# A change to a kernel

A Trainium2 kernel in raw Bass. Each change is traced through the code before it is run; then its result is given, and at the end why.

## The inputs

From the reference program:

~~~python
D_MODEL = 1024
BATCH = 1
SEQ = 256
DEPTH = 2
DEC_BATCH = 8
DEC_SEQ = 4
PAST_LEN = 2048
PAGE_SIZE = 128
N_MIXERS = 2
N_SSM_LAYERS = (DEPTH + 1) // 2
N_NSA_LAYERS = DEPTH // 2
MIX_WIDTH = D_MODEL
N_MEM = 256
MEM_HEADS = 4
MEM_HEAD_DIM = 64
MEM_WIDTH = MEM_HEADS * MEM_HEAD_DIM
SSM_WIDTH = MIX_WIDTH - MEM_WIDTH
SSM_GROUP = 16
SSM_GROUPS = SSM_WIDTH // SSM_GROUP
SSM_STATE = 64
DT_MIN = 1e-3
DT_MAX = 1e-1
NSA_HEAD_DIM = 64
NSA_HEADS = (MIX_WIDTH - MEM_WIDTH) // NSA_HEAD_DIM
NSA_KV_HEADS = 3
NSA_GROUP = NSA_HEADS // NSA_KV_HEADS
NSA_WIDTH = NSA_HEADS * NSA_HEAD_DIM
NSA_KV_WIDTH = NSA_KV_HEADS * 2 * NSA_HEAD_DIM
CMP_BLOCK = 32
CMP_STRIDE = 16
CMP_HIDDEN = 2 * NSA_HEAD_DIM
SEL_BLOCK = 64
SEL_TOP = 16
WINDOW = 512
SLC_Q_BLOCK = 32
WIN_Q_BLOCK = 128
SSM_IN = SSM_WIDTH + MEM_WIDTH
NSA_IN = NSA_WIDTH + 3 * NSA_KV_WIDTH + 3 * NSA_HEADS + MEM_WIDTH
D_FF = -(-8 * D_MODEL // (3 * 256)) * 256
RMS_EPS = 1e-6
NEG = -1e30
BIG = 1e30
~~~

The reference program's inputs, by name, type and shape:

~~~text
x_prompt: float32 [1, 256, 1024]
x_sample: float32 [8, 4, 1024]
mem_prompt: float32 [1, 256, 1024]
state_ssm_re: float32 [1, 8, 48, 64]
state_ssm_im: float32 [1, 8, 48, 64]
cache_cmp_kv: float32 [1, 160, 128, 3, 2, 64]
cache_slc_kv: float32 [1, 160, 128, 3, 2, 64]
cache_win_kv: float32 [1, 8, 512, 3, 2, 64]
cache_mem_kv: float32 [2, 8, 256, 4, 2, 64]
page_table: int32 [8, 16]
norm_mix_pre: float32 [2, 1024]
norm_mix_post: float32 [2, 1024]
norm_ffn_pre: float32 [2, 1024]
norm_ffn_post: float32 [2, 1024]
w_out: float32 [2, 1024, 1024]
w_mem_kv: float32 [2, 1024, 512]
w_ffn_in: float32 [2, 1024, 5632]
w_ffn_out: float32 [2, 2816, 1024]
ssm_w_in: float32 [1, 1024, 1024]
ssm_a_re: float32 [1, 48, 64]
ssm_a_im: float32 [1, 48, 64]
ssm_log_dt: float32 [1, 48]
ssm_b_re: float32 [1, 48, 64, 16]
ssm_b_im: float32 [1, 48, 64, 16]
ssm_c_re: float32 [1, 48, 16, 64]
ssm_c_im: float32 [1, 48, 16, 64]
ssm_d: float32 [1, 768]
ssm_w_glu: float32 [1, 768, 768]
ssm_b_glu: float32 [1, 768]
nsa_w_in: float32 [1, 1024, 2212]
nsa_cmp_pe: float32 [1, 32, 2, 64]
nsa_cmp_w1: float32 [1, 32, 2, 64, 128]
nsa_cmp_b1: float32 [1, 2, 128]
nsa_cmp_w2: float32 [1, 2, 128, 64]
~~~

## The kernel

This version passes the check below. Parts that the changes do not touch are left out, as marked.

~~~python
from contextlib import ExitStack
import concourse.bass as bass
from concourse import mybir
import numpy as np
F32 = mybir.dt.float32
I32 = mybir.dt.int32
ALU = mybir.AluOpType
ACT = mybir.ActivationFunctionType
AX_X = mybir.AxisListType.X
SP, POOL = mybir.EngineType.SP, mybir.EngineType.Pool
P = 128
D = 1024
KC = D // P
TP = 256
B = 8
TS = 4
T = TP + B * TS
FF = 2816
FC = FF // P
# ... lines 20 to 22 left out
SEG = 64
NSEG = TP // SEG
OCT = 8
NO = SC // OCT
H = 3
G = 4
PAGE = 128
NPG = 16
PG_STEP = 4
PAST = NPG * PAGE
NCMP = PAST // 16 - 1
NCP = TP // 16 - 1
WIN = 512
# ... lines 36 to 41 stand in the diff
SEQ_TAB = 2 * np.pi
N_MEM_SLAB, N_IN_SLAB, N_GLU_SLAB, N_OUT_SLAB, N_NSA_SLAB = 2, 4, 3, 4, 9
FI, FO = FC, 2 * KC
C1 = {"ident": (0, 128), "ones": (128, 256), "tau": (256, 320), "halfpi": (320, 321), "eps": (321, 322)}
C1N = 322
_c2 = [("causal", 384), ("cmask_d", 30), ("cmask_m", 30), ("cmp_d", NCMP), ("win_d", WIN), ("new_d", 32),
       ("slope", 3), ("gsel", 4), ("same", 128), ("earlier", 33 * 33), ("spread", 128)]
C2, _at = {}, 0
# ... lines 50 to 60 left out
class Banks:
# ... lines 62 to 69 left out
        trips, per, full0, free0 = self.loop
# ... lines 71 to 75 left out
    def fill(self, pe, key, b, i=None):
        per = self.loop[1][b] if self.loop else 0
        before = self.n_free[b]
        if self.loop:
            pe.wait_ge(self.free[b], i * per + before)
        elif before:
            pe.wait_ge(self.free[b], before)
        self.n_full[b] += 1
        self.n_free[b] += 1
        self.uses[key] = (b, self.n_full[b], per, before)
    def filled(self, ins, key):
        ins.then_inc(self.full[self.uses[key][0]], 1)
    def _value(self, v, per, i):
        return v if not per or i is None else i * per + v
    def take(self, eng, key, i=None):
        b, v, per, _ = self.uses[key]
        eng.wait_ge(self.full[b], self._value(v, per, i))
    def give(self, ins, key):
        ins.then_inc(self.free[self.uses[key][0]], 1)
    def wait_given(self, eng, key, i=None):
        b, _, per, before = self.uses[key]
        eng.wait_ge(self.free[b], self._value(before + 1, per, i))
    def wait_former(self, eng, key, i=None):
        b, _, per, before = self.uses[key]
# ... lines 100 to 109 left out
        i, per, n0 = self.lp
# ... lines 111 to 113 left out
    def tick(self, ins):
        ins.then_inc(self.sem, 1)
        self.n += 1
# ... lines 117 to 121 left out
    def step(self, ins):
        self.tick(ins)
        self.sync()
def trunk_kernel(nc, x_in, mem_in, cst1_in, cst2_in, slcd_in, prm_in, bmat_in, cmat_in, w8_in, wglu_in, wfi_in, wfo_in,
# ... lines 126 to 128 left out
    with ctx:
# ... lines 130 to 136 left out
        M_ = sb("mixed", KC * T)
        HID = sb("hidden", FC * T)
        W_ = sb("slabs", SLOTS * SLAB)
        AR = sb("arena", 12288)
        KV = sb("cmp_kv", 4 * H * NCMP + B * H * 64)
        U = sb("phase", 8704)
# ... lines 143 to 149 left out
        X = X_[:, :].rearrange("p (k t) -> p k t", t=T)
        Hn = Hn_[:, :].rearrange("p (k t) -> p k t", t=T)
        Z = Z_[:, :].rearrange("p (k t) -> p k t", t=T)
        M = M_[:, :].rearrange("p (k t) -> p k t", t=T)
        HD = HID[:, :].rearrange("p (k t) -> p k t", t=T)
# ... lines 155 to 158 left out
        def c2(name):
            a, b = C2[name]
            return XT[:, a:b]
# ... lines 162 to 164 left out
        ident, ones = c1("ident"), c1("ones")
# ... lines 166 to 171 left out
        QMB = AR[:, 9728:10752].rearrange("p (c b r) -> p c b r", c=2, b=B)
        MP = [AR[:, 10752 + 512 * j:11264 + 512 * j].rearrange("p (t n) -> p t n", t=2) for j in range(2)]
        MPT = AR[:, 11776:12288]
        PG = [AR[:, 6144 * s:6144 * s + 6144].rearrange("p (g c h s) -> p g c h s", g=NPG, c=16, h=H) for s in range(2)]
        BT = [HID[:, 3072 * r:3072 * r + 3072].rearrange("p (c n) -> p c n", n=P) for r in range(2)]
        R0 = Z_[:, 8 * T:8 * T + SC * SEG]
        R0S = Z_[:, 8 * T + SC * SEG:8 * T + SC * SEG + SC * B * TS]
        BX = [KV[:, 768 * r:768 * r + 768].rearrange("p (c j) -> p c j", j=32) for r in range(3)]
        BIN = [XT[:, 768 * r:768 * r + 768].rearrange("p (c j) -> p c j", j=32) for r in range(2)]
        W1S = U[:, 0:4096].rearrange("p (c a j f) -> p c a j f", c=2, a=2, j=8)
        COS = U[:, 4096:5632].rearrange("p (c t) -> p c t", t=SEG)
        SIN = U[:, 5632:7168].rearrange("p (c t) -> p c t", t=SEG)
        CM = [U[:, 7168 + 768 * r:7936 + 768 * r].rearrange("p (c j) -> p c j", j=32) for r in range(2)]
# ... lines 185 to 188 left out
        KCT = KV[:, 0:4 * H * NCMP].rearrange("p (b n) -> p b n", b=4)
        VC = KV[:, 4 * H * NCMP:].rearrange("p (b n) -> p b n", b=B)
        HCMP = [sb("cmp_hidden", H * NCMP)[:, :], XT[:, 2048:2048 + H * NCMP]]
        W1P = U[:, 0:4096].rearrange("p (a j f) -> p a j f", a=2, j=16)
        PTC = HID[:, 0:3072].rearrange("p (g q) -> p g q", q=TP)
        SU = [HID[:, 3072 + 768 * r:3840 + 768 * r].rearrange("p (g n) -> p g n", g=2) for r in range(2)]
        KD = HID[:, 4608:6144].rearrange("p (j n) -> p j n", n=TP)
# ... lines 196 to 201 left out
        MISC = HCMP[0]
        GP = MISC[:, 0:72].rearrange("p (t n) -> p t n", t=2)
        GS = MISC[:, 72:108]
        GR = MISC[:, 108:117]
        CMX, CSM = MISC[:, 120:144], MISC[:, 144:168]
        NM, RS, RW = [STAT[:, 80:84], STAT[:, 84:88]], [STAT[:, 88:92], STAT[:, 92:96]], MISC[:, 168:172]
        IMP = MISC[:, 180:279].rearrange("p (h j) -> p h j", h=H)
        MS = MISC[:, 279:378].rearrange("p (h j) -> p h j", h=H)
        NS, SS = STAT[:, 60:69], STAT[:, 69:78]
        QBD = U[:, 8288:8672].rearrange("p (b h r) -> p b h r", b=4, h=H)
        Q0 = Hn_[:, 384:768].rearrange("p (h r) -> p h r", h=H)
        VN = Hn_[:, 768:1152].rearrange("p (j e) -> p j e", e=64)
        PC = Hn_[:, 1152:1536].rearrange("p (h n) -> p h n", h=H)
        PTN = Hn_[:, 1536:1920]
        PCT = Hn_[:, 1920:2304]
        GT = HID[:, 6200:6236].rearrange("p (n g) -> p n g", g=G)
# ... lines 218 to 224 stand in the diff
        WK = AR[:, 0:6144].rearrange("p (b h n) -> p b h n", b=4, h=H)
        WV = AR[:, 6144:12288].rearrange("p (b t n) -> p b t n", b=B, t=4)
        KP = [AR[:, 6144 * s:6144 * s + 6144].rearrange("p (g h n) -> p g h n", g=NPG, h=H) for s in range(2)]
        VP = [AR[:, 3072 * s:3072 * s + 3072].rearrange("p (g n) -> p g n", g=NPG) for s in range(4)]
        BK = [ctx.enter_context(nc.psum_tensor(f"bank{b}", [P, 512], F32)) for b in range(8)]
        banks = Banks([sem(f"bank{b}_full") for b in range(8)], [sem(f"bank{b}_free") for b in range(8)])
        x_loaded, cst_loaded, prm_loaded, smat_loaded = sem("x_loaded"), sem("cst_loaded"), sem("prm_loaded"), sem("smat_loaded")
        memt_loaded, mkv_loaded, w1_loaded = sem("memt_loaded"), sem("mkv_loaded"), sem("w1_loaded")
# ... lines 233 to 251 left out
        kpage_loaded = [[sem(f"key_pages{s}_{c}_loaded") for c in range(2)] for s in range(2)]
        vpage_loaded = [sem(f"value_pages{s}_loaded") for s in range(4)]
        win_used = sem("window_values_used")
        kv_stored, kd_done, kept = sem("kv_stored"), sem("prompt_keys_copied"), sem("slc_values_used")
# ... lines 256 to 262 left out
        def page_numbers(eng, which, b, i, pool_in):
            at = PT[0:1, bass.ds(i * PG_STEP + b * NPG, PG_STEP)]
            return nc.values_load_multi_w_load_instructions(at, engines=[which], min_val=0, max_val=pool_in.shape[0] - 1)[1]
        def page(pool_in, r):
            return pool_in[bass.ds(r, 1), :, :].rearrange("a p n -> p (a n)")
        def load_key_pages(eng, which, b, s):
            with eng.Fori(0, NPG // PG_STEP) as i:
                for u, r in enumerate(page_numbers(eng, which, b, i, slck_in)):
                    lo = 64 * (b % 2)
                    dst = AR[lo:lo + 64, bass.ds(i * (384 * PG_STEP) + (6144 * s + 384 * u), 384)]
                    eng.dma_start(dst, page(slck_in, r)).then_inc(kpage_loaded[s][b % 2], 16)
        def load_value_pages(eng, which, b, s):
            with eng.Fori(0, NPG // PG_STEP) as i:
                for u, r in enumerate(page_numbers(eng, which, b, i, slcv_in)):
                    dst = AR[:, bass.ds(i * (192 * PG_STEP) + (3072 * s + 192 * u), 192)]
                    eng.dma_start(dst, page(slcv_in, r)).then_inc(vpage_loaded[s], 16)
        def wait_value_slot(eng, b):
# ... lines 280 to 284 left out
            else:
                eng.wait_ge(kept, b - 3)
# ... lines 287 to 290 left out
        def release(n, key=None, half=None):
            if key is not None:
                b, v, per, _ = banks.uses[key]
# ... lines 294 to 296 left out
        FIRST = {}
# ... lines 298 to 318 left out
        def _(pe):
# ... lines 320 to 355 left out
            def mem_project(l):
# ... lines 357 to 375 left out
                for c in range(2):
                    for t in range(2):
                        ins = nc.tensor.transpose(BK[b][:, 256 * c + P * t:256 * c + P * t + P],
                                                  MKV[:, t, 256 * c:256 * c + P], ident)
# ... lines 380 to 476 left out
            def compress(u, c, i):
                key = ("hc", u, c)
                banks.fill(pe, key, 5 + c, i)
                if c == 0:
                    pe.wait_ge(page_loaded[u], i * (16 * NPG) + 16 * NPG)
# ... lines 482 to 501 left out
            def channel_mixer(l):
# ... lines 503 to 528 left out
                banks.wait_given(pe, ("fi", l, "last", 1))
# ... lines 530 to 589 left out
            gemm("out", 0, M, KC, N_OUT_SLAB, KC, post=post(1), ready=lambda k: pe.wait_ge(mix_done, k + 1) if k < 6 else None)
# ... lines 591 to 594 left out
            def gates(wt):
# ... lines 596 to 598 left out
                for j, (t0, n) in enumerate(((0, P), (P, P), (TP, B * TS))):
# ... lines 600 to 614 left out
            banks.filled(nc.tensor.matmul(BK[4][:, 0:36], c2("spread")[0:32, :], GS[0:32, :], start=True, stop=True), "rowgates")
# ... lines 616 to 626 left out
            for b3 in range(3):
                key = ("vt", b3)
                banks.fill(pe, key, b3)
                for jj in range(2):
                    for t in range(2):
                        ins = nc.tensor.transpose(BK[b3][:, P * (2 * t + jj):P * (2 * t + jj) + P],
                                                  Z[:, 9 + 2 * b3 + jj, t * P:t * P + P], ident)
# ... lines 634 to 646 left out
            for par in range(2):
                key = ("pcs", par)
                banks.fill(pe, key, 5 + par)
                r = 64 * par
                for t in range(2):
                    for h in range(H):
                        for gg in range(2):
                            n = (t * H + h) * 2 + gg
                            ins = nc.tensor.matmul(BK[5 + par][:, NCP * n:NCP * n + NCP], Z[r:r + 64, 2 * h + gg, t * P:t * P + P],
# ... lines 656 to 658 left out
            for n in range(6):
                key = ("pct", n)
                banks.fill(pe, key, 5 + n % 2)
                for g in range(2):
                    for t in range(2):
                        ins = nc.tensor.transpose(BK[5 + n % 2][0:NCP, 256 * g + P * t:256 * g + P * t + P],
                                                  SCP[:, t, 2 * n + g, :], ident)
# ... lines 666 to 672 left out
            def unit_scores(n):
                h, par, br = n // 4, n // 2 % 2, n % 2
                r = 64 * par
                keys = Z[0:64, 9 + 3 * br + h, 0:TP] if par == 0 else KD[64:128, 3 * br + h, :]
                for gg in range(2):
# ... lines 678 to 681 left out
                    banks.filled(nc.tensor.matmul(BK[b][:, P:P + TP], Z[r:r + 64, 2 * h + gg, P:TP], keys, start=True, stop=True), key)
            def unit_turn(n):
                pe.wait_ge(u_prob, n + 1)
                for gg in range(2):
                    key = ("ut", n, gg)
                    banks.fill(pe, key, 4 + gg)
                    for j in range(3):
                        ins = nc.tensor.transpose(BK[4 + gg][:, P * j:P * j + P], SU[n % 2][:, gg, P * j:P * j + P], ident)
                    banks.filled(ins, key)
            def unit_pv(n):
                h, par, br = n // 4, n // 2 % 2, n % 2
                r = 64 * par
                if n % 4 == 0:
                    banks.fill(pe, ("po", h), 6)
                if br == 0:
                    for gg in range(2):
                        nc.tensor.matmul(BK[6][r:r + 64, TP * gg:TP * gg + TP], VCP[0:NCP, 64 * h:64 * h + 64],
                                         PTC[0:NCP, 4 * h + par + 2 * gg, :], start=(gg == 0), stop=False, skip_group_check=True)
                for gg in range(2):
                    banks.wait_given(pe, ("ut", n, gg))
                    nc.tensor.matmul(BK[6][r:r + 64, TP * gg:TP * gg + TP], VT[:, 0, 3 * br + h, :], PTU[n % 2][:, gg, 0:TP],
                                     start=False, stop=False, skip_group_check=True)
                    ins = nc.tensor.matmul(BK[6][r:r + 64, TP * gg + P:TP * gg + TP], VT[:, 1, 3 * br + h, :],
                                           PTU[n % 2][:, gg, TP:TP + P], start=False, stop=(br == 1), skip_group_check=True)
# ... lines 706 to 731 left out
            for j3 in range(2):
                key = ("vn", j3)
                banks.fill(pe, key, 4 + j3)
                for j in range(3):
                    ins = nc.tensor.transpose(BK[4 + j3][0:32, P * j:P * j + P], Z[:, 9 + 3 * j3 + j, TP:T], ident)
# ... lines 737 to 739 left out
            for j in range(6):
                ins = nc.tensor.matmul(BK[0][:, 32 * j:32 * j + 32], Q0[0:64, j % 3, :], Z[0:64, 9 + j, TP:T], start=True, stop=True)
            banks.filled(ins, "snew")
            banks.fill(pe, "scs", 1)
            for b in range(4):
                for h in range(H):
                    ins = nc.tensor.matmul(BK[1][32 * b:32 * b + 32, P * h:P * h + NCMP], QBD[:, b, h, :],
                                           KCT[:, b, NCMP * h:NCMP * h + NCMP], start=True, stop=True)
# ... lines 748 to 750 left out
                key = ("sws", h)
                banks.fill(pe, key, (2, 3, 4)[h])
                for b in range(4):
                    ins = nc.tensor.matmul(BK[(2, 3, 4)[h]][32 * b:32 * b + 32, :], QBD[:, b, h, :], WK[:, b, h, :],
                                           start=True, stop=True)
                banks.filled(ins, key)
            pe.wait_ge(imp_done, 1)
# ... lines 758 to 766 stand in the diff
                key = ("swt", t)
                banks.fill(pe, key, t % 4)
                for h in range(H):
                    if t < 4:
                        ins = nc.tensor.transpose(BK[t % 4][:, P * h:P * h + P], SW[:, h, P * t:P * t + P], ident)
                    else:
                        ins = nc.tensor.transpose(BK[t % 4][0:32, P * h:P * h + P], SW[:, h, WIN:WIN + 32], ident)
# ... lines 774 to 801 stand in the diff
                banks.fill(pe, key, g % 4)
                for h in range(H):
                    if g == 0:
                        pe.wait_ge(ss_prob, h + 1)
                    ins = nc.tensor.transpose(BK[g % 4][:, P * h:P * h + P], S_SLC[:, h, P * g:P * g + P], ident)
                banks.filled(ins, key)
            banks.fill(pe, ("st", NPG), 4)
# ... lines 809 to 832 stand in the diff
                norm_chunk(6, m)
            channel_mixer(1)
        S5 = SP5[:, :].rearrange("p (n c) -> p n c", c=SC)
        DT, TH, RR, U1, T0, T1, T2, CRE, CIM, CARRY0, CARRY1, T3, T4 = (S5[:, j, :] for j in range(13))
        CARRY = S5[:, 9:11, :]
        CB = STAT[:, 0:2]
        BLEND = STAT[:, 2:18]
        NMAX, RSUM, RINV = STAT[:, 20:22], STAT[:, 24:26], STAT[:, 28:30]
        ZERO = STAT[:, 40:56].rearrange("p (r c) -> p r c", r=2)
        H0 = pr("h0").rearrange("p (r c b) -> p r c b", r=2, c=SC)
        MAGIC = 1.5 * 2.0 ** 23
# ... lines 844 to 849 stand in the diff
            act.dma_start(U[:, 0:4096], w1s_in).then_inc(w1_loaded, 16)
            act.dma_start(AR[:, 0:4096], memk_in[0]).then_inc(mkv_loaded, 16)
            act.dma_start(AR[:, 4096:8192], memv_in[0]).then_inc(mkv_loaded, 16)
            act.wait_ge(x_loaded, 16)
            def squares(norm, m):
                A(Hn[:, m, :], X[:, m, :], ACT.Square).then_inc(sq_done, 1)
            def root(norm):
# ... lines 857 to 872 left out
            def mem_attend(l):
# ... lines 874 to 894 left out
                for r in range(2):
                    o = BK[3][64 * r:64 * r + 64, 0:128].rearrange("p (c b g) -> p c b g", c=2, b=B)[:, :, :, 4 * r:4 * r + 4]
                    d = M[64 * r:64 * r + 64, 6:8, TP:T].rearrange("p c (b t) -> p c b t", b=B)
# ... lines 898 to 900 left out
            def turned(l, hd):
# ... lines 902 to 904 left out
                if hd % 2 == 1:
                    key = ("mo", l, hd // 2)
                    banks.take(act, key)
                    banks.give(A(M[:, 6 + hd // 2, 0:TP], BK[3][:, 0:TP], ACT.Copy), key)
# ... lines 909 to 914 left out
            def channel_mixer(l):
                def silu(u, i=None):
                    key = ("fi", l, u if i is not None else "last", 0)
                    up = ("fi", l, u if i is not None else "last", 1)
# ... lines 919 to 922 left out
                with act.Fori(0, FI // SLOTS) as i:
# ... lines 924 to 942 left out
            for r in range(2):
                for part in range(2):
# ... lines 945 to 947 left out
                    for q in range(4):
                        dst = BT[r][32 * q:32 * q + 32, :, :].rearrange("p (k q) n -> p k q n", q=4)[:, 4 * part:4 * part + nk, q, :]
                        src = BK[banks.uses[key][0]][32 * q:32 * q + 32, 0:P * nk].rearrange("p (k n) -> p k n", n=P)
                        ins = A(dst, src, ACT.Copy)
                    banks.give(ins, key)
            mem_attend(0)
            def hidden(u, c, i):
                key = ("hc", u, c)
                banks.take(act, key, i)
                src = BK[5 + c][:, 0:387].rearrange("p (h n) -> p h n", n=129)[:, :, 1:1 + NCMP]
                banks.give(A(HCMP[c].rearrange("p (h n) -> p h n", h=H), src, ACT.Gelu_apprx_tanh, bias=CB[:, c:c + 1]), key)
            def keys_out(u, i):
                banks.take(act, ("ck", u), i)
                dst = KCT[64 * u:64 * u + 64, bass.ds(i, 1), :].rearrange("p a n -> p (a n)")
                banks.give(A(dst, BK[7][64 * u:64 * u + 64, 0:H * NCMP], ACT.Copy), ("ck", u))
            def values_out(u, i):
                banks.take(act, ("cv", u), i)
                dst = VC[0:NCMP, bass.ds(i * 2 + u, 1), :].rearrange("p a n -> p (a n)")
                banks.give(A(dst, BK[7][0:NCMP, 0:H * 64], ACT.Copy), ("cv", u))
            banks.wait_given(act, "pe")
            with act.Fori(0, 4) as i:
# ... lines 969 to 991 left out
            C = lambda out, in_: A(out, in_, ACT.Copy)
# ... lines 993 to 1008 left out
            for b3 in range(3):
                banks.take(act, ("vt", b3))
                src = BK[b3][:, :].rearrange("p (t j n) -> p t j n", t=2, j=2)[:, :, :, 64:128]
                banks.give(C(VT[:, :, 2 * b3:2 * b3 + 2, :], src), ("vt", b3))
            banks.take(act, "pck")
            banks.give(C(KCP, BK[3][:, 0:H * NCP]), "pck")
            banks.take(act, "pcv")
            banks.give(C(VCP[0:NCP, :], BK[4][0:NCP, 0:H * 64]), "pcv")
            act.wait_ge(cp_scored, 1)
            A(SCP, SCP, ACT.Exp).then_inc(cp_exp, 1)
            for n in range(6):
                banks.take(act, ("pct", n))
                banks.give(C(PTC[0:NCP, 2 * n:2 * n + 2, :].rearrange("p g q -> p (g q)"), BK[5 + n % 2][0:NCP, :]), ("pct", n))
            def scores_out(step):
                b, c, h = step // 12, step // 3 % 4, step % 3
                banks.take(act, ("sk", step))
                banks.give(C(S_SLC[32 * b:32 * b + 32, h, WIN * c:WIN * c + WIN], BK[7][32 * b:32 * b + 32, :]), ("sk", step))
            for n in range(14):
# ... lines 1027 to 1036 left out
                if 1 <= n < 13:
                    for gg in range(2):
                        key = ("ut", n - 1, gg)
                        banks.take(act, key)
                        banks.give(C(PTU[(n - 1) % 2][:, gg, :], BK[4 + gg][:, 0:3 * P]), key)
                if n >= 2:
                    scores_out(4 * (n - 2) + 1)
                if n >= 2 and (n - 2) % 4 == 3:
                    h = (n - 2) // 4
                    banks.take(act, ("po", h))
                    banks.give(C(M[:, 2 * h:2 * h + 2, 0:TP], BK[6][:, :].rearrange("p (c n) -> p c n", c=2)), ("po", h))
                for j in range(2 if n >= 2 else 0):
                    scores_out(4 * (n - 2) + 2 + j)
            for j3 in range(2):
                banks.take(act, ("vn", j3))
                src = BK[4 + j3][0:32, 0:3 * P].rearrange("p (j n) -> p j n", j=3)[:, :, 64:128]
                banks.give(C(VN[0:32, 3 * j3:3 * j3 + 3, :], src), ("vn", j3))
            def row_exp(buf, j0, started, n, done):
                act.wait_ge(started, n)
                for h in range(H):
                    ins = A(buf(h), buf(h), ACT.Exp, bias=NS[:, j0 + h:j0 + h + 1], accum_out=SS[:, j0 + h:j0 + h + 1])
                ins.then_inc(done, 1)
# ... lines 1059 to 1068 stand in the diff
                act.wait_ge(ss_max, h + 1)
# ... lines 1070 to 1078 stand in the diff
            root(5)
            for m in range(KC):
                act.wait_ge(x_done, 2 * KC + m + 1)
                squares(6, m)
            root(6)
            channel_mixer(1)
            root(7)
        @block.gpsimd
        def _(pool):
            tt = nc.gpsimd.tensor_tensor
            ch = Chain(pool, pool_seq)
            nc.gpsimd.memset(HID[:, 0:6144], 0.0).then_inc(bt_cleared, 1)
            def query_blocks(l, zq):
# ... lines 1092 to 1094 left out
                for c in range(2):
                    for r in range(2):
                        dst = at(QMB[64 * r:64 * r + 64, c, :, :], 4 * r, [[72, B], [1, TS]])
                        src = Z[64 * r:64 * r + 64, zq + c, TP:T].rearrange("p (b t) -> p b t", b=B)
                        ins = nc.gpsimd.tensor_copy(dst, src)
# ... lines 1100 to 1107 left out
            def states(o, width, cos, sin, sample, wait):
# ... lines 1109 to 1122 left out
                ch.tick(tt(hi, hi, tb, ALU.add))
                ch.sync()
                if sample:
                    for r in range(2):
                        src = sh(hb[:, 512 * r:512 * r + nn])[:, :, :, TS - 1]
                        ins = nc.gpsimd.tensor_copy(H0[:, r, OCT * o:OCT * o + OCT, :], src)
                else:
                    src = hb.rearrange("p (r c t) -> p r c t", r=2, c=OCT)[:, :, :, SEG - 1]
                    ins = tt(CARRY[:, :, OCT * o:OCT * o + OCT], src, ZERO, ALU.add)
                ins.then_inc(h5_done, 1)
            pool.wait_ge(trig_done, 2)
            with pool.Fori(0, NSEG) as i:
                ch.begin_loop(i, 6 * NO)
                for o in range(NO):
                    b, v, per, _ = banks.uses["y0"]
# ... lines 1138 to 1142 left out
            def few(x, o):
                return x[:, OCT * o:OCT * o + OCT, 0:TS].unsqueeze(2).to_broadcast([P, OCT, B, TS])
            banks.take(pool, "y2", NSEG - 1)
            for o in range(NO):
                if o == 2:
                    banks.take(pool, "u0")
                states(o, B * TS, few(COS, o), few(SIN, o), True, NO * NSEG + o + 1)
# ... lines 1150 to 1161 left out
        def _(dve):
            V = nc.vector
            ch = Chain(dve, dve_seq)
            tt, ts, stt = V.tensor_tensor, V.tensor_scalar, V.scalar_tensor_tensor
            def mean_square(norm):
# ... lines 1167 to 1169 left out
                banks.give(ts(RST[:, :], BK[7][:, 0:T], 1.0 / D, EPS, ALU.mult, ALU.add), key)
            def pre_norm(norm):
                mean_square(norm)
                dve.wait_ge(rt_done, norm + 1)
                ch.step(V.reciprocal(RST[:, :], RST[:, :]))
# ... lines 1175 to 1177 left out
            def post_norm(norm):
                mean_square(norm)
                dve.wait_ge(rt_done, norm + 1)
                ch.step(V.reciprocal(RST[:, :], RST[:, :]))
# ... lines 1182 to 1184 left out
                for k in range(KC):
                    tt(X[:, k, :], X[:, k, :], Z[:, k, :], ALU.add).then_inc(x_done, 1)
            def mem_soft(l):
                for hd in range(5):
# ... lines 1189 to 1194 left out
                    V.tensor_reduce(NMAX[:, 0:n], BK[b][:, 0:256 * n].rearrange("p (t n) -> p t n", n=256), AX_X,
                                    ALU.max, negate=True).then_inc(nmax_done, 1)
                    banks.wait_given(dve, key)
                    ch.step(V.reciprocal(RINV[:, 0:n], RSUM[:, 0:n]))
                    for t in range(n):
                        ins = ts(MP[b][:, t, :], MP[b][:, t, :], RINV[:, t:t + 1], None, ALU.mult)
                        if t == n - 1:
                            ins.then_inc(prob_done, 1)
            def channel_mixer(l):
                def gate(u, i=None):
                    key = ("fi", l, u if i is not None else "last", 0)
                    up = ("fi", l, u if i is not None else "last", 1)
                    banks.wait_given(dve, key, i)
                    banks.take(dve, up, i)
                    dst = HD[:, FI - 1, :] if i is None else HD[:, bass.ds(i * SLOTS + u, 1), :].rearrange("p a n -> p (a n)")
                    banks.give(tt(dst, Z[:, 8 + u % SLOTS, :], BK[2 * (u % SLOTS) + 1][:, 0:T], ALU.mult), up)
                with dve.Fori(0, FI // SLOTS) as i:
# ... lines 1212 to 1220 left out
            ch.step(ts(U1, TH, 1.0 / (2 * np.pi), None, ALU.mult))
            ch.step(ts(T1, U1, MAGIC, MAGIC, ALU.add, ALU.subtract))
# ... lines 1223 to 1225 left out
            ch.step(tt(SIN, U1.unsqueeze(2).to_broadcast(shape), c1("tau").unsqueeze(1).to_broadcast(shape), ALU.mult))
            ch.step(ts(COS, SIN, MAGIC, MAGIC, ALU.add, ALU.subtract))
            ch.step(tt(SIN, SIN, COS, ALU.subtract))
            stt(COS, SIN, 0.25, SIN, ALU.is_gt, ALU.subtract).then_inc(trig_arg, 1)
# ... lines 1230 to 1232 left out
            ch.tick(V.tensor_copy(r0, RR.unsqueeze(2).to_broadcast(shape)))
            ch.tick(V.tensor_copy(r0s, RR.unsqueeze(2).unsqueeze(3).to_broadcast([P, SC, B, TS])))
            ch.sync()
            ch.tick(V.memset(r0[:, :, 0], 0.0))
            ch.tick(V.memset(r0s[:, :, :, 0], 0.0))
            for r in range(2):
                ch.tick(tt(H0[:, r, :, :], H0[:, r, :, :], RR.unsqueeze(2).to_broadcast([P, SC, B]), ALU.mult))
# ... lines 1240 to 1245 left out
            ch.tick(ts(T1, T1, -1.0, None, ALU.add))
            ch.step(tt(T3, T3, T4, ALU.add))
            ch.tick(V.reciprocal(T3, T3))
# ... lines 1249 to 1269 left out
            tt(BX[1], BX[1], BX[2], ALU.add).then_inc(bx_done, 1)
# ... lines 1271 to 1275 left out
            def scan_unit(o, key, width, cos, sin, sample, i, before):
# ... lines 1277 to 1312 left out
                V.tensor_tensor_scan(w[:, 512:512 + nn], d0, w[:, 512:512 + nn], 0.0, ALU.mult, ALU.add).then_inc(scanned, 1)
            def y_unit(o, key, width, i):
                banks.take(dve, key, i)
                for ku in range(2):
                    k = 2 * o + ku
                    z = Z[:, k, TP:T] if i is None else Z[:, k, bass.ds(i * SEG, SEG)]
                    ins = stt(z, z, pr("d")[:, k:k + 1], BK[4][:, ku * width:ku * width + width], ALU.mult, ALU.add)
# ... lines 1320 to 1323 left out
            with dve.Fori(0, NSEG) as i:
# ... lines 1325 to 1332 left out
            def few(x, o):
                return x[:, OCT * o:OCT * o + OCT, 0:TS].unsqueeze(2).to_broadcast([P, OCT, B, TS])
            for o in range(NO):
                scan_unit(o, f"t5{o}", B * TS, few(COS, o), few(SIN, o), True, None, NO * NSEG + (o - 1 if o == 2 else 0))
                y_unit(o, f"u{o}", B * TS, None)
            for m in range(6):
                banks.wait_given(dve, ("glu", 0, m))
                tt(M[:, m, :], Hn[:, m, :], Z[:, m, :], ALU.mult).then_inc(mix_done, 1)
# ... lines 1341 to 1348 left out
            banks.give(tt(GT, BK[4][:, 0:36].rearrange("p (n g) -> p n g", g=G),
                          c2("gsel").unsqueeze(1).to_broadcast([P, 9, G]), ALU.mult), "rowgates")
            banks.wait_given(dve, "rowgates")
            ch.tick(V.tensor_reduce(GR, GT, AX_X, ALU.add))
            for m in range(9, 15):
                banks.wait_given(dve, ("in", 1, m))
            V.tensor_copy(KD[64:128, :, :], Z[0:64, 9:15, 0:TP]).then_inc(kd_done, 1)
            ch.step(V.memset(QBD, 0.0))
            for g in range(G):
                src = Z[64 * (g % 2):64 * (g % 2) + 64, g // 2:6:2, TP:T]
                for c in range(2):
                    dst = QBD[64 * c:64 * c + 64, :, :, 16 * c + 4 * g:16 * c + 4 * g + 4]
                    ins = V.tensor_copy(dst, src.rearrange("p h (b c t) -> p b h c t", b=4, c=2)[:, :, :, c, :])
# ... lines 1362 to 1366 left out
            cd = c2("cmask_d").rearrange("p (t n) -> p t n", t=2)
            cm = c2("cmask_m").rearrange("p (t n) -> p t n", t=2)
            for par in range(2):
                key = ("pcs", par)
                banks.take(dve, key)
                v = BK[5 + par][:, 0:12 * NCP].rearrange("p (t h g n) -> p t h g n", t=2, h=H, g=2)
                for h in range(H):
                    for gg in range(2):
                        hd = 4 * h + par + 2 * gg
                        ins = stt(SCP[:, :, hd, :], cd, slopes[hd], v[:, :, h, gg, :], ALU.mult, ALU.add)
# ... lines 1377 to 1385 left out
            ch.step(V.tensor_reduce(CMX, scp, AX_X, ALU.max, negate=True))
            tt(scp, scp, CMX.unsqueeze(2).to_broadcast(full), ALU.add).then_inc(cp_scored, 1)
            dve.wait_ge(cp_exp, 1)
            ch.step(tt(SCP, SCP, cm.unsqueeze(2).to_broadcast([P, 2, 12, NCP]), ALU.mult))
            ch.step(V.tensor_reduce(CSM, scp, AX_X, ALU.add))
            ch.step(ts(CSM, CSM, 1e-30, None, ALU.max))
            ch.step(V.reciprocal(CSM, CSM))
            banks.wait_given(dve, "gates")
            ch.step(tt(CSM.rearrange("p (t g) -> p t g", t=2), CSM.rearrange("p (t g) -> p t g", t=2), GP[:, :, 0:12], ALU.mult))
            tt(scp, scp, CSM.unsqueeze(2).to_broadcast(full), ALU.mult).then_inc(cp_prob, 1)
            def unit_max(n):
                h, par = n // 4, n // 2 % 2
# ... lines 1398 to 1401 left out
                for gg in range(2):
                    banks.take(dve, ("us", n, gg))
                    banks.give(stt(s[:, gg, :], c2("causal"), slopes[4 * h + par + 2 * gg], BK[2 * (n % 2) + gg][:, 0:3 * P],
                                   ALU.mult, ALU.add), ("us", n, gg))
                for gg in range(2):
                    banks.wait_given(dve, ("us", n, gg))
                ch.step(V.tensor_reduce(NM[n % 2][:, 0:2], s[:, :, 0:P], AX_X, ALU.max, negate=True))
                V.tensor_reduce(NM[n % 2][:, 2:4], s[:, :, P:3 * P], AX_X, ALU.max, negate=True).then_inc(u_max, 1)
            def unit_prob(n):
                h, par, br = n // 4, n // 2 % 2, n % 2
# ... lines 1412 to 1414 left out
                ch.step(V.reciprocal(RW, RS[n % 2]))
                o = (1 + br) * 12 + 4 * h + par
                rw = RW.rearrange("p (t g) -> p t g", t=2)
                ch.step(tt(rw, rw, GP[:, :, o:o + 3:2], ALU.mult))
                for gg in range(2):
                    for t in range(2):
                        s = SU[n % 2][:, gg, P * t:P * t + P * (t + 1)]
                        ins = ts(s, s, RW[:, 2 * t + gg:2 * t + gg + 1], None, ALU.mult)
# ... lines 1423 to 1431 left out
            for g in range(G):
                src = Z[64 * (g % 2):64 * (g % 2) + 64, g // 2:6:2, TP:T]
                dst = Q0[0:64, :, :].rearrange("p h (b g t) -> p h b g t", b=B, g=G)[:, :, :, g, :]
                ins = V.tensor_copy(dst, src.rearrange("p h (b t) -> p h b t", b=B))
# ... lines 1436 to 1438 left out
            slope = c2("slope")
            banks.take(dve, "snew")
            for j in range(6):
                dst = SNEW[:, j, :] if j < 3 else SW[:, j - 3, WIN:WIN + 32]
                ins = stt(dst, c2("new_d"), slope[:, j % 3:j % 3 + 1], BK[0][:, 32 * j:32 * j + 32], ALU.mult, ALU.add)
# ... lines 1444 to 1448 left out
            ch.tick(V.memset(PC[:, :, NCMP], 0.0))
            for h in range(H):
                ins = stt(PC[:, h, 0:NCMP], c2("cmp_d"), slope[:, h:h + 1], BK[1][:, P * h:P * h + NCMP], ALU.mult, ALU.add)
# ... lines 1452 to 1456 left out
            V.tensor_reduce(NS[:, 6:9], PC[:, :, 0:NCMP], AX_X, ALU.max, negate=True).then_inc(sc_max, 1)
            for h in range(H):
                banks.take(dve, ("sws", h))
                banks.give(stt(SW[:, h, 0:WIN], c2("win_d"), slope[:, h:h + 1], BK[(2, 3, 4)[h]][:, :], ALU.mult, ALU.add), ("sws", h))
# ... lines 1461 to 1463 left out
            V.tensor_reduce(NS[:, 3:6], SW, AX_X, ALU.max, negate=True).then_inc(sw_max, 1)
            dve.wait_ge(sc_exp, 1)
            ch.step(V.reciprocal(SS[:, 6:9], SS[:, 6:9]))
            for h in range(H):
                ch.tick(ts(PC[:, h, 0:NCMP], PC[:, h, 0:NCMP], SS[:, 6 + h:7 + h], None, ALU.mult))
            ch.sync()
            pc4 = PC.rearrange("p h (j n) -> p h j n", n=4)
            ch.step(V.tensor_reduce(IMP[:, :, 0:NBLK], pc4, AX_X, ALU.add))
            tt(IMP[:, :, 1:NBLK], IMP[:, :, 1:NBLK], pc4[:, :, 0:NBLK - 1, 3], ALU.add).then_inc(imp_done, 1)
            dve.wait_ge(imp_done, 1)
            for h in range(H):
                ins = ts(PC[:, h, 0:NCMP], PC[:, h, 0:NCMP], GR[:, h:h + 1], None, ALU.mult)
# ... lines 1476 to 1479 left out
            ch.step(V.reciprocal(SS[:, 3:6], SS[:, 3:6]))
            ch.step(tt(SS[:, 3:6], SS[:, 3:6], GR[:, 6:9], ALU.mult))
            for h in range(H):
                ins = ts(SW[:, h, :], SW[:, h, :], SS[:, 3 + h:4 + h], None, ALU.mult)
                if h < 2:
                    ch.tick(ins)
            ins.then_inc(sw_prob, 1)
            banks.take(dve, "imp")
            banks.give(V.tensor_copy(IMP[:, :, 0:NBLK], BK[5][:, 0:H * NBLK].rearrange("p (h j) -> p h j", h=H)), "imp")
            banks.wait_given(dve, "imp")
# ... lines 1490 to 1504 stand in the diff
                if n < H:
                    s = S_SLC[:, n, :]
                    ch.tick(stt(s[:, 0:PAST], SLCD, slope[:, n:n + 1], s[:, 0:PAST], ALU.mult, ALU.add))
                    ch.tick(V.tensor_copy(s[:, PAST:PAST + 32], SNEW[:, n, :]))
                    ch.sync()
                    blk = s[:, 0:PAST].rearrange("p (j i) -> p j i", i=64)
                    ch.step(tt(blk, blk, MS[:, n, 0:NBLK].unsqueeze(2).to_broadcast([P, NBLK, 64]), ALU.add))
                    V.tensor_reduce(NS[:, n:n + 1], s, AX_X, ALU.max, negate=True).then_inc(ss_max, 1)
                if n:
                    dve.wait_ge(ss_exp, n)
                    ch.step(V.reciprocal(SS[:, n - 1:n], SS[:, n - 1:n]))
                    ch.step(tt(SS[:, n - 1:n], SS[:, n - 1:n], GR[:, 2 + n:3 + n], ALU.mult))
                    s = S_SLC[:, n - 1, :]
# ... lines 1518 to 1533 stand in the diff
            post_norm(7)
        @block.sync
        def _(sp):
            sources = {}
            for l in range(2):
                base8 = 0 if l == 0 else 10
                for s in range(N_MEM_SLAB):
# ... lines 1541 to 1551 left out
            def wait_release(n):
                for l in range(2):
                    first = FIRST["fi", l]
                    if first <= n < first + FI // SLOTS * SLOTS:
                        s, v, per = released[first + (n - first) % SLOTS]
                        sp.wait_ge(s, v + per * ((n - first) // SLOTS))
                        return
                s, v, _ = released[n]
                sp.wait_ge(s, v)
            def load(n):
                if n >= SLOTS:
                    wait_release(n - SLOTS)
                src, w = sources[n]
                sp.dma_start(W[:, n % SLOTS, 0:w], src).then_inc(slab_loaded[n % SLOTS], 16)
# ... lines 1566 to 1568 left out
            def load_mixer_in(l):
                first = FIRST["fi", l]
                for u in range(SLOTS):
                    load(first + u)
                with sp.Fori(0, FI // SLOTS - 1) as i:
                    for u in range(SLOTS):
                        s, v, per = released[first + u]
                        sp.wait_ge(s, i * per + v)
                        src = wfi_in[l, bass.ds(i * SLOTS + (SLOTS + u), 1), :, :].rearrange("a p n -> p (a n)")
                        sp.dma_start(W[:, (first + u) % SLOTS, :], src).then_inc(slab_loaded[(first + u) % SLOTS], 16)
                for n in range(first + FI // SLOTS * SLOTS, first + FI):
# ... lines 1580 to 1586 left out
            sp.dma_start(U[:, 7168:8704], cmat_in).then_inc(smat_loaded, 16)
# ... lines 1588 to 1599 left out
            def load_pages(b, s):
                with sp.Fori(0, NPG // PG_STEP) as i:
                    for u, r in enumerate(page_numbers(sp, SP, b, i, cmp_in)):
                        dst = AR[:, bass.ds(i * (384 * PG_STEP) + (6144 * s + 384 * u), 384)]
                        sp.dma_start(dst, page(cmp_in, r)).then_inc(page_loaded[s], 16)
# ... lines 1605 to 1621 left out
            sp.dma_start(U[:, 0:4096], w1p_in).then_inc(w1p_loaded, 16)
# ... lines 1623 to 1655 left out
_OUTS = [("y", (P, KC * T)), ("state_prompt", (P, 2, SC)), ("state_sample", (P, 2 * SC * B)),
         ("kv", (P, 9 * T)), ("win_old", (B, WIN - TS, H * 128)), ("mem_kv", (2, P, 2 * 512))]
def _constants():
    f = np.float32
    c1 = np.zeros((P, C1N), f)
    c1[:, slice(*C1["ident"])] = np.eye(P)
# ... lines 1662 to 1665 left out
    c2 = np.zeros((P, C2N), f)
    q = np.arange(P)[:, None]
    def put(name, v):
        c2[:, slice(*C2[name])] = np.broadcast_to(v, (P, C2[name][1] - C2[name][0]))
    k = np.arange(256)[None, :]
    d0 = np.where(k[:, :P] <= q, k[:, :P] - q, NEG)
    d1 = np.where(k <= P + q, k - P - q, NEG)
# ... lines 1673 to 1675 left out
    put("cmask_d", np.where(dist >= 0, -dist, NEG))
    put("cmask_m", dist >= 0)
    g, t = (q // 4) % 4, q % 4
    put("cmp_d", 16 * np.arange(NCMP)[None, :] + 31 - PAST - t)
    w = np.arange(WIN)[None, :]
    put("win_d", np.where(w > t, w - WIN - t, NEG))
    bt = np.arange(32)[None, :]
    put("new_d", np.where((bt // 4 == q // 16) & (bt % 4 <= t), bt % 4 - t, NEG))
    slopes = np.exp2(-8.0 * (np.arange(12) + 1.0) / 12).reshape(H, G)
# ... lines 1685 to 1688 left out
    put("earlier", (j[None, :] < j[:, None]).reshape(1, -1))
# ... lines 1690 to 1694 left out
    return c1, c2, slcd
def kernel(**inputs):
# ... lines 1697 to 1706 left out
    c1, c2, slcd = _constants()
# ... lines 1708 to 1778 left out
~~~

## The check

Each version is built for the chip and then run in the instruction-level simulator with its race detector on. The run must end, and the outputs must be finite and agree with the reference within bounds. A version can fail by a data race, a semaphore race, a deadlock, NaN or inf, wrong values, a read of memory that it has not written, or a refusal by the build. The simulator fills memory that was never written with NaN and refuses most reads of bytes that still belong to an earlier tile.

## Change 1, to the kernel above

~~~diff
--- before.py
+++ after.py
@@ -36,6 +36,7 @@
 NROW = 128
 NBLK = PAST // 64
 NEG = -1e30
+TAKEN = -1e30
 EPS = 1e-6
 SLOTS = 3
 SLAB = 2048
@@ -218,7 +219,8 @@
         SW = HID[:, 0:3 * 544].rearrange("p (h n) -> p h n", h=H)
         PTW = HID[:, 1632:3168].rearrange("p (t n) -> p t n", t=4)
         S_SLC = U[:, 0:3 * 2080].rearrange("p (h n) -> p h n", h=H)
-        RK = [HID[:, 3200 + 1089 * r:4289 + 1089 * r].rearrange("p (j i) -> p j i", i=33) for r in range(2)]
+        TOP = MISC[:, 172:180]
+        SO = U[:, 0:768].rearrange("p (c n) -> p c n", c=4)
         SNEW = HID[:, 6240:6336].rearrange("p (h n) -> p h n", h=H)
         PTS = HID[:, 0:6144]
         SLCD = U[:, 6240:6240 + PAST]
@@ -758,9 +760,10 @@
             banks.fill(pe, "imp", 5)
             banks.filled(nc.tensor.matmul(BK[5][:, 0:96], c2("same"), IMP[:, :, 0:32], start=True, stop=True), "imp")
             pe.wait_ge(sc_prob, 1)
-            banks.fill(pe, "sct", 7)
+            banks.wait_given(pe, "imp")
+            banks.fill(pe, "sct", 5)
             for h in range(H):
-                ins = nc.tensor.transpose(BK[7][0:NCMP, P * h:P * h + P], PC[:, h, 0:NCMP], ident)
+                ins = nc.tensor.transpose(BK[5][0:NCMP, P * h:P * h + P], PC[:, h, 0:NCMP], ident)
             banks.filled(ins, "sct")
             pe.wait_ge(sw_prob, 1)
             for t in range(5):
@@ -774,28 +777,21 @@
                 banks.filled(ins, key)
             for j3 in range(2):
                 banks.wait_given(pe, ("vn", j3))
-            banks.fill(pe, "so", 6)
-            def new_values(br, first):
-                for h in range(H):
-                    ins = nc.tensor.matmul(BK[6][0:64, P * h:P * h + P], VN[0:32, 3 * br + h, :], PTN[0:32, P * h:P * h + P],
-                                           start=(first and h == 0), stop=(not first), skip_group_check=True)
-                return ins
-            banks.wait_given(pe, ("swt", 4))
-            new_values(1, True)
+            banks.fill(pe, "so0", 6)
+            banks.fill(pe, "so1", 7)
+            def seq_pv(b, probs, values, first=False, last=False):
+                r = 64 * (b % 2)
+                out = BK[6 + b // 4][r:r + 48, 192 * (b // 2 % 2):192 * (b // 2 % 2) + 192]
+                return nc.tensor.matmul(out, probs[:, 48 * b:48 * b + 48], values, start=first, stop=last, skip_group_check=True)
             banks.wait_given(pe, "sct")
             for b in range(B):
-                for h in range(H):
-                    o = P * h + 16 * b
-                    nc.tensor.matmul(BK[6][0:64, o:o + 16], VC[0:NCMP, b, 64 * h:64 * h + 64], PCT[0:NCMP, o:o + 16],
-                                     start=False, stop=False, skip_group_check=True)
-            for t in range(4):
+                seq_pv(b, PCT[0:NCMP, :], VC[0:NCMP, b, :], first=b // 2 % 2 == 0)
+            for t in range(5):
                 banks.wait_given(pe, ("swt", t))
             for b in range(B):
-                for h in range(H):
-                    o = P * h + 16 * b
-                    for t in range(4):
-                        ins = nc.tensor.matmul(BK[6][0:64, o:o + 16], WV[:, b, t, 64 * h:64 * h + 64], PTW[:, t, o:o + 16],
-                                               start=False, stop=False, skip_group_check=True)
+                seq_pv(b, PTN[0:32, :], VN[0:32, 3:6, :])
+                for t in range(4):
+                    ins = seq_pv(b, PTW[:, t, :], WV[:, b, t, :])
             ins.then_inc(win_used, 1)
             for g in range(NPG):
                 key = ("st", g)
@@ -809,24 +805,32 @@
             for h in range(H):
                 ins = nc.tensor.transpose(BK[4][0:32, P * h:P * h + P], S_SLC[:, h, PAST:PAST + 32], ident)
             banks.filled(ins, ("st", NPG))
-            for g in range(NPG - 4, NPG):
+            for g in range(NPG - 4, NPG + 1):
                 banks.wait_given(pe, ("st", g))
-            with pe.Fori(0, B // 4) as i:
-                for u in range(4):
-                    pe.wait_ge(vpage_loaded[u], i * 256 + 256)
+            for b in range(B):
+                pe.wait_ge(vpage_loaded[b % 4], 256 * (b // 4 + 1))
+                for g in range(NPG):
+                    ins = seq_pv(b, PTS[:, 384 * g:384 * g + 384], VP[b % 4][:, g, :])
+                ins.then_inc(kept, 1)
+                ins = seq_pv(b, PTN[0:32, :], VN[0:32, 0:3, :], last=True)
+                if b % 4 == 3:
+                    banks.filled(ins, f"so{b // 4}")
+            for q in range(2):
+                banks.wait_given(pe, f"so{q}")
+            for par in range(2):
+                banks.fill(pe, ("sot", par), 4 + par)
+                r = 64 * par
+                for j in range(B // 2):
                     for h in range(H):
-                        for g in range(NPG):
-                            ins = nc.tensor.matmul(BK[6][0:64, bass.ds(i * 64 + (P * h + 16 * u), 16)],
-                                                   VP[u][:, g, 64 * h:64 * h + 64],
-                                                   PTS[:, bass.ds(i * 64 + (384 * g + P * h + 16 * u), 16)],
-                                                   start=False, stop=False, skip_group_check=True)
-                    ins.then_inc(kept, 1)
-            banks.wait_given(pe, ("st", NPG))
-            banks.filled(new_values(0, False), "so")
+                        ins = nc.tensor.matmul(BK[4 + par][0:64, 64 * h + 16 * j:64 * h + 16 * j + 16],
+                                               SO[r:r + 48, j, 64 * h:64 * h + 64], ident[r:r + 48, r + 16 * h:r + 16 * h + 16],
+                                               start=True, stop=True)
+                banks.filled(ins, ("sot", par))
             for c in range(3):
                 banks.wait_given(pe, ("mo", 1, c))
                 banks.wait_given(pe, ("po", c))
-            banks.wait_given(pe, "so")
+            for par in range(2):
+                banks.wait_given(pe, ("sot", par))
             gemm("out", 1, M, KC, N_OUT_SLAB, KC, post=post(5))
             norm_chunk(5, 7)
             for m in range(KC):
@@ -844,6 +848,10 @@
         TWO_PI = 6.283185
         def at(ap, off, dims):
             return bass.AP(ap.tensor, ap.offset + off, [list(ap.ap[0])] + dims)
+        def by_head(x):
+            return x.rearrange("p (h b r) -> p b h r", h=H, b=B)
+        def by_seq(x):
+            return x.rearrange("p (b h r) -> p b h r", h=H, b=B)
         @block.scalar
         def _(act):
             A = nc.scalar.activation
@@ -1059,10 +1067,11 @@
             row_exp(lambda h: PC[:, h, 0:NCMP], 6, sc_max, 1, sc_exp)
             row_exp(lambda h: SW[:, h, :], 3, sw_max, 1, sw_exp)
             banks.take(act, "sct")
-            banks.give(C(PCT[0:NCMP, :], BK[7][0:NCMP, 0:384]), "sct")
+            banks.give(C(by_seq(PCT[0:NCMP, :]), by_head(BK[5][0:NCMP, 0:384])), "sct")
             for t in range(5):
                 banks.take(act, ("swt", t))
-                ins = C(PTW[:, t, :], BK[t % 4][:, 0:384]) if t < 4 else C(PTN[0:32, :], BK[t % 4][0:32, 0:384])
+                n, dst = (P, PTW[:, t, :]) if t < 4 else (32, PTN[0:32, :])
+                ins = C(by_seq(dst), by_head(BK[t % 4][0:n, 0:384]))
                 banks.give(ins, ("swt", t))
             act.wait_ge(win_used, 1)
             for h in range(H):
@@ -1070,9 +1079,9 @@
                 A(S_SLC[:, h, :], S_SLC[:, h, :], ACT.Exp, bias=NS[:, h:h + 1], accum_out=SS[:, h:h + 1]).then_inc(ss_exp, 1)
             for g in range(0, NPG, 2):
                 banks.take(act, ("st", g))
-                banks.give(C(PTS[:, 384 * g:384 * g + 384], BK[g % 4][:, 0:384]), ("st", g))
+                banks.give(C(by_seq(PTS[:, 384 * g:384 * g + 384]), by_head(BK[g % 4][:, 0:384])), ("st", g))
             banks.take(act, ("st", NPG))
-            banks.give(C(PTN[0:32, :], BK[4][0:32, 0:384]), ("st", NPG))
+            banks.give(C(by_seq(PTN[0:32, :]), by_head(BK[4][0:32, 0:384])), ("st", NPG))
             act.wait_ge(kv_stored, 16)
             for m in range(KC):
                 out_evac("out", 1, 5, m)
@@ -1490,15 +1499,11 @@
             ch.tick(V.memset(IMP[:, :, 0:1], -NEG))
             ch.tick(V.memset(IMP[:, :, NBLK - 1:NBLK + 1], -NEG))
             ch.sync()
-            sq = [P, NBLK + 1, NBLK + 1]
             for h in range(H):
-                other, own = IMP[:, h, :].unsqueeze(1).to_broadcast(sq), IMP[:, h, :].unsqueeze(2).to_broadcast(sq)
-                ch.tick(tt(RK[0], other, own, ALU.is_gt))
-                ch.step(tt(RK[1], other, own, ALU.is_equal))
-                ch.step(tt(RK[1], RK[1], c2("earlier").rearrange("p (j i) -> p j i", i=33), ALU.mult))
-                ch.step(tt(RK[0], RK[0], RK[1], ALU.add))
-                ch.step(V.tensor_reduce(MS[:, h, :], RK[0], AX_X, ALU.add))
-            ch.step(ts(MS, MS, 15.5, NEG, ALU.is_gt, ALU.mult))
+                for _ in range(2):
+                    ch.step(V.max(TOP, IMP[:, h, :]))
+                    ch.step(V.match_replace(IMP[:, h, :], TOP, IMP[:, h, :], TAKEN))
+            ch.step(ts(MS, IMP, 0.5 * TAKEN, NEG, ALU.is_gt, ALU.mult))
             banks.wait_given(dve, ("sk", 47))
             dve.wait_ge(slcd_loaded, 16)
             for n in range(H + 1):
@@ -1518,16 +1523,26 @@
                     ts(s, s, SS[:, n - 1:n], None, ALU.mult).then_inc(ss_prob, 1)
             for g in range(1, NPG, 2):
                 banks.take(dve, ("st", g))
-                banks.give(V.tensor_copy(PTS[:, 384 * g:384 * g + 384], BK[g % 4][:, 0:384]), ("st", g))
-            banks.take(dve, "so")
-            for g in range(G):
-                src = BK[6][0:64, 0:384].rearrange("p (h b g t) -> p h b g t", h=H, b=B, g=G)[:, :, :, g, :]
-                dst = M[64 * (g % 2):64 * (g % 2) + 64, g // 2:6:2, TP:T].rearrange("p h (b t) -> p h b t", b=B)
-                ins = V.tensor_copy(dst, src)
-                if g < 3:
-                    ch.tick(ins)
-                else:
-                    banks.give(ins, "so")
+                banks.give(V.tensor_copy(by_seq(PTS[:, 384 * g:384 * g + 384]), by_head(BK[g % 4][:, 0:384])), ("st", g))
+            for q in range(2):
+                banks.take(dve, f"so{q}")
+                for r in (0, 64):
+                    ins = V.tensor_copy(SO[r:r + 48, 2 * q:2 * q + 2, :].rearrange("p c n -> p (c n)"), BK[6 + q][r:r + 48, 0:384])
+                    if r:
+                        banks.give(ins, f"so{q}")
+                    else:
+                        ch.tick(ins)
+            for par in range(2):
+                banks.take(dve, ("sot", par))
+                for g in range(G):
+                    src = BK[4 + par][0:64, 0:192].rearrange("p (h j g t) -> p h j g t", h=H, j=B // 2, g=G)[:, :, :, g, :]
+                    dst = M[64 * (g % 2):64 * (g % 2) + 64, g // 2:6:2, TP:T]
+                    dst = dst.rearrange("p h (j c t) -> p h j c t", c=2, t=TS)[:, :, :, par, :]
+                    ins = V.tensor_copy(dst, src)
+                    if g < 3:
+                        ch.tick(ins)
+                    else:
+                        banks.give(ins, ("sot", par))
             post_norm(5)
             pre_norm(6)
             channel_mixer(1)
~~~

### Trace

1. Hunks in order.
 - Constant `TAKEN = -1e30`.
 - `RK` goes; `TOP = MISC[:, 172:180]` and `SO = U[:, 0:768]` (4 by 192) come.
 - PE: `"sct"` moves from bank 7 to bank 5, behind a wait on `"imp"`.
 - PE: `"so"` (bank 6) becomes `"so0"`/`"so1"` (banks 6, 7), with `seq_pv` writing 48 by 192 per sequence.
 - PE: the value loop is unrolled on `vpage_loaded` and `kept`; `("sot", par)` turns the result back through banks 4 and 5.
 - `by_head`/`by_seq` reorder the ACT and DVE copies of PCT, PTW, PTN and PTS.
 - DVE: ranking becomes `V.max` plus `V.match_replace`; evacuation goes bank, SO, bank, M.

2. Memory of the new names. MISC views end at `RW` 168:172 and resume at `IMP` 180:279, so TOP's 172:180 is free. SO covers U columns 0 to 767, the first part of S_SLC for h=0. Could PE still be reading S_SLC there? SO's first write follows `banks.take(dve, "so0")`, whose increment sits on a matmul issued after every `"st"` transpose. The Trainium skill's TensorE page says matmuls complete in program order, so those reads are done. ACT's exponentials came before DVE's own scaling through `ss_exp`. Closed.

3. Bank 5. PE fills `"imp"`, waits `sc_prob`, then `banks.wait_given(pe, "imp")`. Can this cycle? DVE takes `"imp"` after raising `sc_prob` and `sw_prob`. The latter needs ACT's `sw_exp`, and ACT's two `row_exp` calls precede its take of `"sct"`. Nothing there waits on `"sct"`, so no cycle. Semaphore counts: DVE's give of imp raises free[5] to before+1; ACT's give of sct follows the PE transposes, hence follows that give. DVE's `wait_given(dve, "imp")` can only be met first by its own give. Ordered.

4. Probability layout. The transposed column is 128h+16b+r. `by_head` views it as (h b r), and `by_seq` views the destination as (b h r), so column 48b+16h+r receives it. At b=0, h=2 it is 32..47; at b=5, h=1 it is 256..271; at b=7, h=2 it is 368..383. Both views have three free dimensions of 8, 3, 16 and 384 elements. `probs[:, 48b:48b+48]` is then one sequence with all three heads.

5. `seq_pv` shapes. Stationary is K by 48; moving is K by 192 from `VC[0:NCMP, b, :]`, `WV[:, b, t, :]`, `VP[b % 4][:, g, :]`, or three slots of 64 from VN. Output b=0: bank 6 rows 0..47, columns 0..191. b=3: bank 6 rows 64..111, columns 192..383. b=7: bank 7 rows 64..111, columns 192..383. Start partitions 0 and 64 are legal column positions, and 192 columns stay inside a bank. VN slots 3:6 are the window branch and 0:3 the selected one, as `3 * br + h` gave before.

6. Accumulation bits. `first=b // 2 % 2 == 0` holds for b=0, 1, 4, 5. Does b=1's start spoil b=0? The PSUM page of the Trainium skill limits the clear to the bank times the written quadrants; b=0 covers quadrants 0 and 1, b=1 covers 2 and 3. b=2 has no start, but b=0 cleared the bits over its columns 192..383, and b=0 set only 0..191. Thus b=2's first product overwrites and later ones add. Bank 7 repeats this. The stop on b=0's last product comes before b=2's later products; the same page says that flag has no effect.

7. Buffer reuse. PTN holds window values, then ACT rewrites it for `("st", NPG)`. ACT waited `win_used`, which sits on the last window product, after all PTN, PCT and PTW reads. PE reads the second PTN after `wait_given` on st 12..16. DVE's PTS writes over PTW follow st transposes, also later than the window products. Closed.

8. Value pages. b=0..3 wait 256 on slots 0..3, b=4..7 wait 512. `kept` rises on the g=15 product of each b, and the loader of b waits `b - 3`; b=4 needs 1, b=7 needs 4. Slot 0 is thus refilled only after its last read. The later VN product does not touch VP. Lines 280 to 284 of the slot wait are left out but unchanged.

9. Banks 6 and 7. `"so0"` is filled at b=3, `"so1"` at b=7. While DVE drains bank 6, PE writes only bank 7, so no collision. The fills wait for the last `po` and `sk` gives. DVE copies rows 0..47 and 64..111 only, all written. SO slot is 2q + b//2%2, that is b//2. The first copy has a tick and the second the give; the VectorE queue is strict FIFO per the skill, and its page's DRAIN note says the next op starts only when the pipe empties. Does the PE reader see the first copy? It has to precede the give on this in-order engine, the signalling form that the former four-part M copy also used. Closed on that ordering, with the overlap of the tail the least explicit point.

10. Turning back. The product is out[e, n] = SO[r+16h+n, j, 64h+e], because `ident[r:r+48, r+16h:r+16h+16]` picks row 16h+n. It lands at column 64h+16j+n. The off-diagonal head blocks are finite and multiplied by zero. DVE reads (h j g t), n=4g+t, and writes M at token 8j+4par+t, chunk 2h+g//2, half g%2. For par=1, j=3, t=3 this is token 31 of 32, right. Bank 4 waits for st 16 and bank 5 for sct. Each product starts anew and none accumulates, so repeated clears are harmless. K=48 begins at partitions 0 or 64 on both operands.

11. Selection. Per h, `V.max` takes eight of 33 values into TOP and `match_replace` marks them; twice gives 16. Three entries are 1e30 (0, 31, 32), all taken in round one if duplicate values match separate elements. Round two has 25 unmarked values, at least zero, so -1e30 never reaches TOP. The threshold -5e29 gives 0 to taken and -1e30 to others, as rank above 15.5 did. Ties at underflowed zero: would a different tie choice show? Such blocks carry vanishing weight in the same steep-slope heads, and first-match order equals `earlier` anyway. The Trainium skill does not state how duplicates match. Every op is a `ch.step`, so TOP and IMP reads are ordered, in-place replacement included.

12. Finish. gemm `"out"` waits on both `sot` gives, which cover all M writes. No cycle, overlap or wrong index was found. The riskiest new access is the SO write over S_SLC, closed by `banks.take(dve, f"so{q}")`; residual doubt rests on duplicate handling in `match_replace`. The forecast is a pass.

Verdict before the run: it passes the check (chance of passing: 86 in 100).

### Result

The version passed the check.

## Why change 1 passed

A near version failed with a data race:

~~~text
PsumBankConflict: PSUM bank conflict (core 0): PE WRITE(bank5) and the earlier PE WRITE(bank5) both use PSUM bank 5, partitions 0-31, and nothing orders them: the earlier instruction is PE instruction #2591 and engine PE is only synchronized with PE instructions through #2520. PSUM collision: two Tensor Engine matmuls from different row tiles (stationary operands at SBUF partitions 0 and 64, tiling mode 64x64) write the same PSUM bank quadrant (partitions 0-63 and 0-63) without ordering. The PE array runs different row tiles of one tiling mode concurrently; on trn2 this is NRT error 1004 (PSUM_COLLISION) at 4 or more fp32 columns per matmul and silently wrong sums at 1-2 columns.
[cut]
~~~

From that version to this one (the hunks that bear on the fault; one other is left out):

~~~diff
--- before.py
+++ after.py
@@ -816,18 +816,20 @@
                 if b % 4 == 3:
                     banks.filled(ins, f"so{b // 4}")
-            banks.fill(pe, "sot", 5)
-            for b in range(B):
-                if b % 4 == 0:
-                    banks.wait_given(pe, f"so{b // 4}")
-                r = 64 * (b % 2)
-                for h in range(H):
-                    ins = nc.tensor.matmul(BK[5][0:64, P * h + 16 * b:P * h + 16 * b + 16],
-                                           SO[r:r + 48, b // 2, 64 * h:64 * h + 64], ident[r:r + 48, r + 16 * h:r + 16 * h + 16],
-                                           start=True, stop=True)
-            banks.filled(ins, "sot")
+            for q in range(2):
+                banks.wait_given(pe, f"so{q}")
+            for par in range(2):
+                banks.fill(pe, ("sot", par), 4 + par)
+                r = 64 * par
+                for j in range(B // 2):
+                    for h in range(H):
+                        ins = nc.tensor.matmul(BK[4 + par][0:64, 64 * h + 16 * j:64 * h + 16 * j + 16],
+                                               SO[r:r + 48, j, 64 * h:64 * h + 64], ident[r:r + 48, r + 16 * h:r + 16 * h + 16],
+                                               start=True, stop=True)
+                banks.filled(ins, ("sot", par))
             for c in range(3):
                 banks.wait_given(pe, ("mo", 1, c))
                 banks.wait_given(pe, ("po", c))
-            banks.wait_given(pe, "sot")
+            for par in range(2):
+                banks.wait_given(pe, ("sot", par))
             gemm("out", 1, M, KC, N_OUT_SLAB, KC, post=post(5))
             norm_chunk(5, 7)
@@ -1531,13 +1533,15 @@
                     else:
                         ch.tick(ins)
-            banks.take(dve, "sot")
-            for g in range(G):
-                src = BK[5][0:64, 0:384].rearrange("p (h b g t) -> p h b g t", h=H, b=B, g=G)[:, :, :, g, :]
-                dst = M[64 * (g % 2):64 * (g % 2) + 64, g // 2:6:2, TP:T].rearrange("p h (b t) -> p h b t", b=B)
-                ins = V.tensor_copy(dst, src)
-                if g < 3:
-                    ch.tick(ins)
-                else:
-                    banks.give(ins, "sot")
+            for par in range(2):
+                banks.take(dve, ("sot", par))
+                for g in range(G):
+                    src = BK[4 + par][0:64, 0:192].rearrange("p (h j g t) -> p h j g t", h=H, j=B // 2, g=G)[:, :, :, g, :]
+                    dst = M[64 * (g % 2):64 * (g % 2) + 64, g // 2:6:2, TP:T]
+                    dst = dst.rearrange("p h (j c t) -> p h j c t", c=2, t=TS)[:, :, :, par, :]
+                    ins = V.tensor_copy(dst, src)
+                    if g < 3:
+                        ch.tick(ins)
+                    else:
+                        banks.give(ins, ("sot", par))
             post_norm(5)
             pre_norm(6)
~~~

The easiest place to break is the turn of SO back into heads. `SO[r:r + 48, ...]` is the stationary operand, with r = 0 for even sequences and 64 for odd. These are two row tiles, yet both write PSUM partitions 0 to 63.

The near version sent both to `BK[5][0:64, ...]`, with r changing at every b and nothing ordering one product after the other. Its message names exactly this: stationary operands at partitions 0 and 64, mode 64x64, one bank. The pair is likely a product of an even b and one of the next odd b; of the two writes only the earlier, #2591, is numbered.

The passing version makes `par` the outer loop and writes `BK[4 + par]`. Bank 4 receives only row tile 0 and bank 5 only row tile 64. The two may overlap in time but never share a bank. On the Vector engine, `banks.take(dve, ("sot", par))` holds the reads of each bank until its own last product is done, and `[:, :, :, par, :]` interleaves the parities in M.

The rule comes from the message and the Trainium skill's PSUM page: different row tiles may not write one bank at the same time. The TensorE page's program-order completion does not lift it. Each product is 16 columns, in the range the message ties to error 1004. The near version's failure on a chip is not run.

The trace in hindsight. The forecast was right, but no step tested the risk that the near run shows. Step 10 checked indices, earlier bank users and clears; it named r and both banks without asking whether row tiles 0 and 64 meet in one bank.

Step 9 is false in "the next op starts only when the pipe empties": the same skill page adds that an op not held starts earlier. Here the second SO copy starts at partition 64 after one at 0, so the page's model holds it.

Step 11 guessed at duplicates and at "vanishing weight" for ties; the pass settles the selection for the tested inputs only. Step 12 is false in that the `sot` gives "cover all M writes": they cover the DVE copies into columns from TP on of chunks 0 to 5, while ACT's writes are covered by the `("mo", 1, c)` and `("po", c)` waits. Step 3 rested on left-out lines for the `sw_exp` wait, step 8 for part of the value-slot wait. The other numbers recount correctly.

To carry over. When matmuls are changed to take stationary slices starting at partitions 0 and 64, list the PSUM bank and output partitions of each row tile, and check that unordered products of different row tiles of one tiling mode do not share a bank quadrant.
